# A change to a kernel

A Trainium2 kernel in raw Bass. Each change is traced through the code before it is run; then its result is given, and at the end why.

## The inputs

From the reference program:

~~~python
D_MODEL = 1024
BATCH = 1
SEQ = 256
DEPTH = 1
MIX_WIDTH = D_MODEL
ATT_HEADS = 8
ATT_HEAD_DIM = 64
ATT_W = ATT_HEADS * ATT_HEAD_DIM
ROPE_DIM = ATT_HEAD_DIM // 4
ROPE_THETA = 500000.0
MOBA_BLOCK = 256
MOBA_TOPK = 3
Q_BLOCK = 64
MLSTM_HEADS = 4
MLSTM_QK_DIM = 64
MLSTM_V_DIM = 128
ML_QK_W = MLSTM_HEADS * MLSTM_QK_DIM
ML_V_W = MLSTM_HEADS * MLSTM_V_DIM
MLSTM_CHUNK = 64
D_FF = 4 * D_MODEL
EPS = 1e-6
IN_SPLITS = (ATT_W, ATT_W, ATT_W, ML_QK_W, ML_QK_W, ML_V_W, ML_V_W, MLSTM_HEADS, MLSTM_HEADS)
IN_WIDTH = 3 * ATT_W + 2 * ML_QK_W + 2 * ML_V_W + 2 * MLSTM_HEADS
DEPTH_2 = 2
ATTN_HEADS = 4
HEAD_DIM = 64
ATTN_W = ATTN_HEADS * 2 * HEAD_DIM
ROT_DIM = HEAD_DIM // 4
Q_BLOCK_2 = 128
CONV_W = 512
CONV_K = 31
D_FF_2 = ((int(math.ceil(8 * D_MODEL / 3)) + 255) // 256) * 256
N_BRANCH = 2
Q_OFF = 0
K_OFF = Q_OFF + ATTN_W
V_OFF = K_OFF + ATTN_W
C_OFF = V_OFF + ATTN_W
G_OFF = C_OFF + 2 * CONV_W
N_IN = G_OFF + N_BRANCH * D_MODEL
N_MOD = 6
def setup_inputs(seed=0):
    out = dict(first_inputs(seed))
    for name, value in second_inputs(seed + 1).items():
        if name != "x":
            out[name + "_2"] = value
    return out
def setup_inputs(seed=0):
    import zlib
    import numpy as np
    out = dict(_drawn_inputs(seed))
    spreads = {}
    factors = {'b_igate': 28.357,
     'g_mlstm_out': 3.505,
     'g_mix_post': 3.405,
     'g_mlp_pre': 4.018,
     'g_mlp_post': 4.231,
     'ada_b_2': 3.423,
     'norm1_g_2': 8.0,
     'lambda_q1_2': 6.925,
     'lambda_k1_2': 5.012,
     'subln_g_2': 38.71,
     'dw_conv_b_2': 25.402,
     'conv_ln_g_2': 45.947,
     'conv_ln_b_2': 43.769,
     'norm2_g_2': 8.0,
     'final_g_2': 32.152,
     'lambda_q2_2': 2.698}
    for name, (base, spread) in spreads.items():
        noise = np.random.default_rng([zlib.crc32(name.encode()), seed]).standard_normal(out[name].shape)
        drawn = base * np.exp(spread * noise) if base else spread * noise
        out[name] = __import__('jax').numpy.asarray(drawn.astype(out[name].dtype))
    for name, factor in factors.items():
        out[name] = (out[name] * factor).astype(out[name].dtype)
    return out
~~~

## The kernel

This version passes the check below. Parts that the changes do not touch are left out, as marked.

~~~python
from contextlib import ExitStack
import numpy as np
import concourse.bass as bass
from concourse import mybir
F32 = mybir.dt.float32
F32R = mybir.dt.float32r
I32 = mybir.dt.int32
ALU = mybir.AluOpType
ACT = mybir.ActivationFunctionType
AX = mybir.AxisListType
P = 128
S = 256
TT = S // P
D = 1024
KD = D // P
GF = 512
GT = GF // P
CK = 4
RING = 3
LEAD = 2
EPS = 1e-6
EPS_SUB = 1e-5
QK = 64
# ... lines 24 to 32 stand in the diff
MH = 4
F0 = 32
LAYERS = 2
MODS = 48
ADA_W = D
ADA_T = ADA_W // P
ADA_GROUPS = MODS // ADA_T
# ... lines 40 to 46 left out
C_ID, C_ROT, C_ONE = 0, P, 2 * P
C_ADD, C_MUL, C_FREQ = 3 * P, 6 * P, 9 * P
C_ALL = 9 * P + 1
def constants():
# ... lines 51 to 53 left out
    half = QK // 8
# ... lines 55 to 72 left out
class Tally:
    def __init__(self):
        self.n = {}
    def __call__(self, name, by=1):
        self.n[name] = self.n.get(name, 0) + by
        return self.n[name]
    def seen(self, name):
        return self.n.get(name, 0)
class Own:
    def __init__(self, eng, sem, steps):
        self.eng, self.sem, self.steps, self.n, self.last = eng, sem, steps, Tally(), None
    def __call__(self, ins, name=None, value=None):
# ... lines 85 to 88 left out
    def settle(self):
        self.eng.wait_ge(self.sem(self.last[0]), self.last[1])
def plan(t):
    chunks, groups = [], {}
    def group(name, w, cols, tiles, start=0):
        _, ids = groups.setdefault(name, (len(groups), []))
        for k in range(start, tiles, CK):
            nk = min(CK, tiles - k)
            rows = w[k * P:(k + nk) * P, :]
            parts, at = [], 0
            for lo, n in cols:
                parts.append((at, n, rows[:, lo:lo + n].rearrange("(k p) f -> p k f", p=P)))
                at += n
            ids.append(len(chunks))
            chunks.append((nk, parts))
# ... lines 104 to 109 left out
    for n in range(8):
        group(("up", n), t["w_up"][0], [(n * GF, GF)], KD)
    for n in range(2):
        group(("down", n), t["w_down"][0], [(n * GF, GF)], 32)
# ... lines 114 to 121 stand in the diff
            for n in range(2):
                group((l, "out", n), t["w_out_2"][l], [(n * GF, GF)], start + CK, start)
        for n in range(11):
            group((l, "ffn", n), t["w_ffn_in_2"][l], [(n * 256, 256), (2816 + n * 256, 256)], KD)
# ... lines 126 to 128 left out
def two_blocks(nc, t, consts, out):
    chunks, groups = plan(t)
    NCH = len(chunks)
# ... lines 132 to 138 left out
    for window, count, share in stages:
# ... lines 140 to 152 left out
    for name, ap, tiles in srcs:
        pack[name] = (NROW, ap, tiles)
        NROW += tiles
    NMOD = LAYERS * MODS
    landed, count = [], [0] * RING
# ... lines 158 to 163 stand in the diff
        def ps(name, shape):
            return ctx.enter_context(nc.psum_tensor(name, shape, F32))
        sems = {}
        def sem(name):
            if name not in sems:
                sems[name] = nc.alloc_semaphore(name)
            return sems[name]
        mm = ps("mm", [P, 4, GF])
        pa = ps("pa", [P, GF])
        pv = [ps(f"pv{i}", [P, GF]) for i in range(3)]
        raw = sb("raw", [P, RING, CK, GF])
        hi = sb("hi", [P, RING, CK, GF], F32R)
        lo = sb("lo", [P, RING, CK, GF], F32R)
# ... lines 177 to 180 left out
        act_hi = sb("act_hi", [P, KD, S], F32R)
        act_lo = sb("act_lo", [P, KD, S], F32R)
        hf = sb("hf", [P, 4, S])
        sq = sb("sq", [P, KD, S])
        rstd = sb("rstd", [P, 2, S])
# ... lines 186 to 189 left out
        convw = sb("convw", [P, LAYERS * GT, TAPS])
        ca = sb("ca", [P, 2, KD])
        cols = sb("cols", [P, 40])
        small = sb("small", [P, 24])
        nlam = sb("nlam", [P, LAYERS])
# ... lines 195 to 229 left out
        mixB = ExitStack()
        qk2 = sb("qk2", [P, KD, S], on=mixB)
        v2 = sb("v2", [P, TT, GF], on=mixB)
        gates = sb("gates", [P, 16, S], on=mixB)
# ... lines 234 to 247 stand in the diff
        last.close()
        u_hi = sb("u_hi", [P, 32, S], F32R)
        u_lo = sb("u_lo", [P, 32, S], F32R)
        outf = ada_raw[:, 0:2].rearrange("p a (t s) -> p (a t) s", s=S)
        ident = cst[:, C_ID:C_ID + P]
        rot = cst[:, C_ROT:C_ROT + P]
        ones = cst[:, C_ONE:C_ONE + P]
        def pcols(name):
            at, _, tiles = pack[name]
            return parT[:, at:at + tiles]
# ... lines 258 to 262 left out
        def freed(name):
            g = groups[name][0]
            return f"group_free{g % 2}", g // 2 + 1
        fill_at = {0: 0, MH: 1}
        ahead_of_norm = [("out", 1), ("down", 1)] + [(l, stage, 1) for l in range(LAYERS) for stage in ("out", "down")]
        todoA = [(("in", 2), 1)] + [(("in", g), j) for g in (3, 4, 5) for j in range(2)]
        def todoB(l):
# ... lines 270 to 275 stand in the diff
            sp.dma_start(cst[:, 0:C_ADD], consts[:, 0:C_ADD]).then_inc(sem("squares_loaded"), 16)
            for half in range(2):
                f = slice(half * D // 2, (half + 1) * D // 2)
                for tt in range(TT):
                    sp.dma_start(xin[:, tt, f], t["x"][0, tt * P:tt * P + P, f]).then_inc(sem(f"x_loaded{half}"), 16)
            sp.dma_start(posi[0:1, 0:S], t["positions"]).then_inc(sem("pos_loaded"), 16)
            sp.dma_start(posi[0:1, S:2 * S], t["positions_2"]).then_inc(sem("pos_loaded"), 16)
            j = 0
            for c, (nk, parts) in enumerate(chunks):
                while j < pieces and ada_pos[j] + 3 == c:
                    i, k = j // ADA_P, j % ADA_P
                    if j >= ADA_RING:
                        sp.wait_ge(sem("ada_used"), j - ADA_RING + 1)
                    src = t["ada_w_2"][i // ADA_GROUPS, k * P:(k + 1) * P, i % ADA_GROUPS * ADA_W:(i % ADA_GROUPS + 1) * ADA_W]
# ... lines 290 to 296 stand in the diff
                    sp.dma_start(raw[:, c % RING, 0:nk, at:at + w], src).then_inc(sem(f"raw_loaded{c % RING}"), 16)
            for i in range(4):
                kh, tt = i // TT, i % TT
                sp.wait_ge(sem(f"out_ready{kh}"), tt + 1)
                f = slice(kh * GF, kh * GF + GF)
                sp.dma_start(out[0, tt * P:tt * P + P, f], outt[:, tt, f]).then_inc(sem("stored"), 16)
            sp.wait_ge(sem("stored"), 64)
        @block.tensor
        def _(pe):
            n = Tally()
            def bank(i):
                used = n.seen(f"bank{i}")
                n(f"bank{i}")
                if used:
                    pe.wait_ge(sem(f"bank{i}_free"), used)
# ... lines 312 to 336 stand in the diff
                    if ready and k % per == 0:
                        wait(ready)
                    ends = j == len(ids) - 1 and kk == nk - 1
# ... lines 340 to 354 stand in the diff
                if c in ada_at:
                    l, q = ada_at[c]
                    i = l * ADA_GROUPS + q
                    pe.wait_ge(sem("ada_used"), (i + 1) * ADA_P)
                    b = bank(2)
                    for f in range(ADA_T):
# ... lines 361 to 369 stand in the diff
                    wait("sq_ready")
                    for k in (2 * pair, 2 * pair + 1):
                        ins = pe.matmul(pa[:, 0:S], ones, sq[:, k, :], start=(k == 0), stop=(k == KD - 1))
                full(ins, "a")
            def keep_warm():
                pe.wait_ge(sem("bank1_free"), n.seen("bank1"))
                for _ in range(WARM):
                    pe.matmul(pv[1][:, 0:S], ident, cst[:, C_ID:C_ID + S], start=True, stop=True)
            def rope(qk, names="qk"):
                for name in names:
                    for j in range(2):
                        i = 2 * j
                        k = (0 if name == "q" else 4) + 2 * j
                        full(pe.matmul(bank(i)[:], rot, qk[:, k:k + 2, :], start=True, stop=True), i)
# ... lines 384 to 390 left out
            def turn(p):
                wait("probs_ready")
# ... lines 393 to 397 left out
            def apply_v(pt, v, f0, width, r0, last):
                pe.wait_ge(sem("bank1_free"), turned.pop(0))
                b = bank(2) if r0 == 0 else pv[2]
                o = b[r0:r0 + width, :]
                pe.matmul(o[:, 0:S], v[:, 0, f0:f0 + width], pt[:, 0:S], start=True, stop=False, skip_group_check=True)
                ins = pe.matmul(o[:, P:S], v[:, 1, f0:f0 + width], pt[:, S:3 * P], start=False, stop=True, skip_group_check=True)
                if last:
                    full(ins, 2)
            def head_squares():
                wait("hsq_ready")
                full(pe.matmul(bank("a")[:, 0:S], ones, sq[:, 0, :], start=True, stop=True), "a")
# ... lines 409 to 433 left out
            pe.wait_ge(sem(freed(("in", 0))[0]), freed(("in", 0))[1])
            rope(qk1, "q")
            chunk(("in", 1), 1, act_hi, act_lo)
            pe.wait_ge(sem(freed(("in", 1))[0]), freed(("in", 1))[1])
# ... lines 438 to 448 left out
            for i in range(UNITS + 1):
# ... lines 450 to 457 left out
                if u == 0:
                    pe.wait_ge(sem(freed(("in", 2))[0]), freed(("in", 2))[1])
# ... lines 460 to 466 left out
            for g in (3, 4):
                pe.wait_ge(sem(freed(("in", g))[0]), freed(("in", g))[1])
# ... lines 469 to 506 left out
            for l in range(LAYERS):
# ... lines 508 to 511 left out
                pe.wait_ge(sem(freed((l, "in", 0))[0]), freed((l, "in", 0))[1])
                rope(qk2, "q")
                chunk((l, "in", 1), 1, act_hi, act_lo)
                chunk((l, "in", 2), 0, act_hi, act_lo, token_major=True)
                pe.wait_ge(sem(freed((l, "in", 1))[0]), freed((l, "in", 1))[1])
                rope(qk2, "k")
# ... lines 518 to 552 stand in the diff
                sum_squares()
                keep_warm()
                for g in range(11):
                    product((l, "ffn", g), act_hi, act_lo, ready="act_ready" if g == 0 else None)
# ... lines 557 to 561 left out
            def turn_output(kh, to):
                wait("outf_ready", GT)
# ... lines 564 to 583 left out
        def _(act):
            a = Own(act, sem, "act_step")
            n = Tally()
            def wait(name, by=1):
                act.wait_ge(sem(name), n(name, by))
            def full(i):
# ... lines 590 to 596 stand in the diff
                    act.wait_ge(sem("mm_done"), c - RING + 1)
                nk = chunks[c][0]
                a(act.activation(hi[:, c % RING, 0:nk, :], raw[:, c % RING, 0:nk, :], ACT.Copy), "hi_done")
            def steps(name):
                for c in groups[name][1]:
                    split(c + LEAD)
            def complete(name):
                act.wait_ge(sem("mm_done"), groups[name][1][-1] + 1)
                return banks(name)
            def evacuate(name, dst, func=ACT.Copy, scale=1.0):
                a(act.activation(dst, complete(name), func, scale=scale), *freed(name))
# ... lines 608 to 612 left out
            def other(func):
                loaded[0] = None
                return func
            def rstd_from(width, eps, slot, n=S):
                log_tables()
                b = full("a")
                a(act.activation(rstd[:, slot, 0:n], b[:, 0:n], ACT.Ln, scale=1.0 / width, bias=small[:, eps:eps + 1]), "banka_free")
                a.settle()
                a(act.activation(rstd[:, slot, 0:n], rstd[:, slot, 0:n], ACT.Exp, scale=-0.5), "rstd_ready")
            def squares_of_x(ready="x_ready"):
                log_tables()
                for pair in range(KD // 2):
                    wait(ready)
                    k = slice(2 * pair, 2 * pair + 2)
                    a(act.activation(sq[:, k, :], x[:, k, :], ACT.Square), "sq_ready")
            def high_of_norm(src, shift=None):
                for k in range(KD):
                    wait("hf_ready")
                    bias = shift[:, k:k + 1] if shift is not None else 0.0
                    a(act.activation(act_hi[:, k, :], src(k), ACT.Identity, bias=bias), "act_hi_ready")
            def high(src, dst, ready, done, scale=1.0):
                wait(ready)
                a(act.activation(dst, src, ACT.Copy, scale=scale), done)
# ... lines 636 to 643 left out
            for r, ap, tiles in list(pack.values())[::2]:
                act.dma_start(rows[r:r + tiles, :], ap.rearrange("(r p) -> r p", p=P)).then_inc(sem("params_loaded"), 16)
            act.dma_start(adab[0:NMOD, :], t["ada_b_2"].rearrange("l (r p) -> (l r) p", p=P)).then_inc(sem("params_loaded"), 16)
            for lo_, hi_ in ((0, 16), (16, TAPS)):
                act.dma_start(cwr[lo_:hi_, :, :], t["dw_conv_w_2"][:, lo_:hi_].rearrange("l j o c -> j (l o) c")).then_inc(sem("conv_weights_loaded"), 16)
# ... lines 649 to 713 left out
            def post_norm(stage):
                log_tables()
                src = complete((stage, 0))
# ... lines 717 to 719 left out
                src = banks((stage, 1))
# ... lines 721 to 740 left out
            steps(("down", 0))
            steps(("down", 1))
            post_norm("down")
            for l in range(LAYERS):
# ... lines 745 to 796 stand in the diff
                for c in out_chunks(l):
                    split(c + LEAD)
                squares_of_x()
                rstd_from(D, 0, 0)
# ... lines 801 to 813 left out
        def _(pool):
            p = Own(pool, sem, "pool_step")
            for r, ap, tiles in list(pack.values())[1::2]:
                pool.dma_start(rows[r:r + tiles, :], ap.rearrange("(r p) -> r p", p=P)).then_inc(sem("more_params_loaded"), 16)
            pairs = lamr[:].rearrange("o (l c) i d -> o l c i d", c=2)
            for i, name in enumerate(("lambda_q1_2", "lambda_k1_2", "lambda_q2_2", "lambda_k2_2")):
                for l in range(LAYERS):
                    pool.dma_start(pairs[0:1, l, i // 2, i % 2, :], t[name][l:l + 1, :]).then_inc(sem("lam_loaded"), 16)
            p(pool.memset(wg[:, :, :], 0.0))
            p.settle()
            for r, col, bias in ((0, 3072, "b_igate"), (F0, 3072 + MH, "b_fgate")):
                pool.dma_start(wg[:, :, r:r + MH], t["w_in"][0, :, col:col + MH].rearrange("(k p) f -> p k f", p=P)).then_inc(sem("gate_weights_loaded"), 16)
                pool.dma_start(gbias[r:r + MH, :], t[bias].rearrange("o h -> h o")).then_inc(sem("gate_weights_loaded"), 16)
        @block.vector
        def _(dve):
            v = Own(dve, sem, "dve_step")
            n = Tally()
            def wait(name, by=1):
                dve.wait_ge(sem(name), n(name, by))
            def full(i):
                wait(f"bank{i}_full")
                return pv[i]
            def link(ins, name=None, value=None):
# ... lines 837 to 845 stand in the diff
            def ada_columns(c):
                if c not in ada_at:
                    return
                l, q = ada_at[c]
                mc = slice(l * MODS + q * ADA_T, l * MODS + (q + 1) * ADA_T)
                link(dve.tensor_tensor(modT[:, mc], full(2)[:, 0:ADA_T], adabT[:, mc], ALU.add), "bank2_free")
# ... lines 852 to 861 left out
            def advance(c):
                split(c + LEAD)
                ada_columns(c - 1)
                for j in range(pieces):
                    if ada_pos[j] == c:
                        ada_piece(j)
            def steps(name):
                for c in groups[name][1]:
                    advance(c)
            def complete(name):
                dve.wait_ge(sem("mm_done"), groups[name][1][-1] + 1)
                return banks(name)
            def low(src, d_hi, d_lo, hi_done, done, scale=None, shift=None):
                wait(hi_done)
                h = d_hi.bitcast(F32)
                if scale is not None:
                    ins = dve.scalar_tensor_tensor(out=d_lo, in0=src, scalar=scale, in1=h, op0=ALU.mult, op1=ALU.subtract)
                elif shift is not None:
                    ins = dve.scalar_tensor_tensor(out=d_lo, in0=src, scalar=shift, in1=h, op0=ALU.add, op1=ALU.subtract)
                else:
                    ins = dve.tensor_tensor(d_lo, src, h, ALU.subtract)
                v(ins, done)
            def normalise(gain, slot, dst, shift=None):
                wait("rstd_ready")
# ... lines 886 to 892 left out
                                               op0=ALU.mult, op1=ALU.mult), "hf_ready")
                    if k >= 2:
                        low_part(k - 2)
                low_part(KD - 2)
# ... lines 897 to 913 stand in the diff
                for q, (lo_, hi_) in enumerate(((0, P), (P, 3 * P))):
                    v(dve.tensor_tensor_reduce(out=s[:, i, lo_:hi_], in0=b[:, lo_:hi_], in1=cst[:, C_ADD + lo_:C_ADD + hi_], scale=-SCALE,
                                               scalar=FAR, op0=ALU.add, op1=ALU.min, accum_out=small[:, 2 + 2 * i + q:3 + 2 * i + q]),
                      "bank0_free" if q else None)
                v.settle()
                dve.sem_inc(sem("max_ready"), 1)
            def rope(qk, blk, names="qk"):
                for j in [j for j in range(4) if "qqkk"[j] in names]:
                    i = 2 * (j % 2)
                    b = full(i)
                    z = hf[:, 0:2, :]
                    k = slice(2 * j, 2 * j + 2)
                    sn = tabs[:, blk, 0:S].unsqueeze(1).to_broadcast([P, 2, S])
                    cs = tabs[:, blk, S:2 * S].unsqueeze(1).to_broadcast([P, 2, S])
                    v(dve.tensor_tensor(z, b[:].rearrange("p (a s) -> p a s", a=2), sn, ALU.mult), f"bank{i}_free")
                    link(dve.tensor_tensor(qk[:, k, :], qk[:, k, :], cs, ALU.mult))
                    link(dve.tensor_tensor(qk[:, k, :], qk[:, k, :], z, ALU.add), "rope_done")
# ... lines 931 to 942 left out
            for j in range(4):
# ... lines 944 to 947 left out
                dve.sem_inc(sem("x_tiles_ready"), 1)
# ... lines 949 to 953 left out
            dve.sem_inc(sem("c_loaded"), 1)
# ... lines 955 to 968 left out
            v(dve.tensor_scalar(convw[:], full(2)[:, 0:32 * LAYERS * GT].rearrange("p (i j) -> p i j", j=32)[:, :, 0:TAPS], 0.5, None, ALU.mult), "bank2_free")
# ... lines 970 to 985 left out
            link(dve.tensor_copy(nlam[:], full(2)[:, 0:LAYERS]), "bank2_free")
# ... lines 987 to 994 left out
            def probs(u, p):
                i = u % 2
                wait("exp_done", 2)
# ... lines 998 to 1000 left out
                v(dve.tensor_scalar(p[:, i, P:3 * P], p[:, i, P:3 * P], r[:, 1:2], None, ALU.mult), "probs_ready")
# ... lines 1002 to 1008 left out
            v(dve.tensor_scalar(gate[:, 1, :], b[F0:F0 + MH, 0:S], gbias[F0:F0 + MH, :], None, ALU.add), "bank2_free")
            v.settle()
            dve.sem_inc(sem("gates_biased"), 1)
            link(dve.memset(gate[:, 7, :], 0.0))
            for i in range(UNITS + 1):
# ... lines 1014 to 1024 left out
                if i >= 2 and i % 2 == 0:
                    h = i // 2 - 1
                    v(dve.tensor_copy(hf[:, h % 2, :], full(2)[:, 0:S]), "bank2_free")
                    v.settle()
                    dve.sem_inc(sem("of_ready"), 1)
            low_of_heads(UNITS // 2 - 1)
            link(dve.tensor_copy(acol[:].rearrange("p t h -> p (t h)"), full(0)[:, 0:8]), "bank0_free")
            def m_args(h):
                dve.wait_ge(sem("bank1_free"), UNITS + h + 1)
# ... lines 1034 to 1036 left out
            def m_weights(h):
# ... lines 1038 to 1042 left out
                dve.sem_inc(sem("mweights_ready"), 1)
            def m_out(h):
# ... lines 1045 to 1050 left out
                link(dve.tensor_tensor(hmA[:, i, :], b[:, 0:S], d, ALU.mult), "bank2_free")
                dve.sem_inc(sem("hm_ready"), 1)
            def m_final(h):
                i = h % 2
                wait("rstd_ready")
                link(dve.scalar_tensor_tensor(out=hf[:, 2 + i, :], in0=hmA[:, i, :], scalar=cols[:, 32 + h:33 + h], in1=rstd[:, i, :],
                                              op0=ALU.mult, op1=ALU.mult))
                dve.wait_ge(sem(freed(("in", 5))[0]), freed(("in", 5))[1])
# ... lines 1059 to 1073 left out
            def post_norm(stage, gain):
                wait("rstd_ready")
                n("half_done")
                for pair in range(KD // 2):
                    name = (stage, pair // 2)
                    src = complete(name)
# ... lines 1080 to 1100 left out
            def update(name, half, gain):
                src = banks(name)
                for f in range(GT):
# ... lines 1104 to 1111 left out
                    if f % 2:
                        v.settle()
                        dve.sem_inc(sem("x_ready"), 1)
            for l in range(LAYERS):
                mod = [modT[:, l * MODS + i * KD:l * MODS + (i + 1) * KD] for i in range(6)]
                gain1, gate1, gain2, gate2 = (cols[:, 8 * i:8 * i + 8] for i in range(4))
                v(dve.scalar_tensor_tensor(out=gain1, in0=mod[1], scalar=1.0, in1=pcols(("norm1", l)), op0=ALU.add, op1=ALU.mult))
# ... lines 1119 to 1208 stand in the diff
                for half in range(2):
                    update((l, "out", half), half, gate1)
                link(dve.scalar_tensor_tensor(out=gain2, in0=mod[4], scalar=1.0, in1=pcols(("norm2", l)), op0=ALU.add, op1=ALU.mult))
                normalise(gain2, 0, lambda k: hf[:, k % 4, :], shift=mod[3])
                for g in range(11):
                    steps((l, "ffn", g))
                    src = complete((l, "ffn", g))
                    wait("silu_gate_ready")
                    link(dve.tensor_tensor(sq[:, 4:6, :], sq[:, 0:2, :], src[:, 1, :].rearrange("p (a s) -> p a s", a=2), ALU.mult), *freed((l, "ffn", g)))
                    dve.sem_inc(sem("u_f32_ready"), 1)
# ... lines 1219 to 1228 left out
            wait("rstd_ready")
# ... lines 1230 to 1254 left out
~~~

## The check

Each version is built for the chip and then run in the instruction-level simulator with its race detector on. The run must end, and the outputs must be finite and agree with the reference within bounds. A version can fail by a data race, a semaphore race, a deadlock, NaN or inf, wrong values, a read of memory that it has not written, or a refusal by the build. The simulator fills memory that was never written with NaN and refuses most reads of bytes that still belong to an earlier tile.

## Change 1, to the kernel above

~~~diff
--- before.py
+++ after.py
@@ -24,9 +24,8 @@
 SCALE = QK ** -0.5
 ATTN_HEADS = 4
 FAR = 3e38
-TAPS_BEFORE, ROPE_AT, TAPS_AFTER = (13, 13, 9, 12, 7, 12), ("", "", "q", "", "k", ""), (0, 0, 2, 0, 2, 0)
-TAPS_PER_UNIT = 9
-CONV_END = 5
+TAPS_AT_IN = (5, 8, 8, 8, 8, 0, 8, 0)
+TAPS_IN_UNIT = (8, 8, 8, 8, 8, 8, 14, 14)
 UNITS = 8
 TAPS = 31
 WARM = 6
@@ -114,8 +113,8 @@
     for l in range(LAYERS):
         w = t["w_in_2"][l]
         for n in (3, 4, 0, 1, 2, 5, 6, 7, 8):
-            group((l, "in", n), w, [(n * GF, GF)], KD)
-        for branch, w_o in (("conv", t["w_conv_o_2"][l]), ("attn", t["w_attn_o_2"][l])):
+            group((l, "in", n), w, [((n + 3) * 256, 256), ((n + 5) * 256, 256)] if n in (3, 4) else [(n * GF, GF)], KD)
+        for branch, w_o in (("attn", t["w_attn_o_2"][l]), ("conv", t["w_conv_o_2"][l])):
             for n in range(2):
                 group((l, branch, n), w_o, [(n * GF, GF)], GT)
         for start in (0, CK):
@@ -158,6 +157,11 @@
     for c, (nk, parts) in enumerate(chunks):
         count[c % RING] += 16 * len(parts)
         landed.append(count[c % RING])
+    whole = [False] * NCH
+    for name, (_, ids) in groups.items():
+        for c in ids:
+            whole[c] = len(name) == 3 and name[1] in ("attn", "conv")
+    splits = list(np.cumsum([not w for w in whole]))
     with ExitStack() as ctx:
         def sb(name, shape, dt=F32, on=ctx):
             return on.enter_context(nc.sbuf_tensor(name, shape, dt))
@@ -234,14 +238,11 @@
         cu = sb("cu", [P, GT, S + TAPS - 1], on=mixB)
         cacc = sb("cacc", [P, GT, S], on=mixB)
         csq = sb("csq", [P, GT, S], on=mixB)
-        o_hi = sb("o_hi", [P, GT, S], F32R, on=mixB)
-        o_lo = sb("o_lo", [P, GT, S], F32R, on=mixB)
-        uc_hi = sb("uc_hi", [P, GT, S], F32R, on=mixB)
-        uc_lo = sb("uc_lo", [P, GT, S], F32R, on=mixB)
+        on = sb("on", [P, GT, S], on=mixB)
         sB = sb("sB", [P, 2, 3 * P], on=mixB)
         pB = sb("pB", [P, 2, 3 * P], on=mixB)
         ptB = sb("ptB", [P, 3 * P], on=mixB)
-        oB = sb("oB", [P, S], on=mixB)
+        oB = sb("oB", [P, 2, S], on=mixB)
         mixB.close()
         last = ExitStack()
         outt = sb("outt", [P, TT, D], on=last)
@@ -270,6 +271,7 @@
             return [((l, "in", g), j) for g in (5, 6, 7, 8) for j in range(2)]
         def out_chunks(l):
             return sorted(groups[(l, "out", 0)][1] + groups[(l, "out", 1)][1])
+        filled, heads_at = Tally(), []
         block = ctx.enter_context(nc.Block())
         @block.sync
         def _(sp):
@@ -290,7 +292,10 @@
                     sp.dma_start(ada_raw[:, j % ADA_RING, :], src).then_inc(sem(f"ada_loaded{j % ADA_RING}"), 16)
                     j += 1
                 if c >= RING:
-                    sp.wait_ge(sem("lo_done"), c - RING + 1)
+                    if whole[c - RING]:
+                        sp.wait_ge(sem("mm_done"), c - RING + 1)
+                    else:
+                        sp.wait_ge(sem("lo_done"), int(splits[c - RING]))
                 if c == 2:
                     sp.dma_start(cst[:, C_ADD:], consts[:, C_ADD:]).then_inc(sem("const_loaded"), 16)
                 for at, w, src in parts:
@@ -312,25 +317,37 @@
                 return pa if i == "a" else pv[i]
             def full(ins, i):
                 ins.then_inc(sem(f"bank{i}_full"), 1)
+                filled(i)
             def wait(name, by=1):
                 pe.wait_ge(sem(name), n(name, by))
-            def tile_products(b0, slot, kk, k, tiles, a_hi, a_lo, ends):
-                w_hi, w_lo = hi[:, slot], lo[:, slot]
+            def products(slot, acts):
+                if len(acts) == 1:
+                    return ((raw[:, slot], acts[0]),)
+                a_hi, a_lo = acts
+                return (hi[:, slot], a_hi), (hi[:, slot], a_lo), (lo[:, slot], a_hi)
+            def tile_products(b0, slot, kk, k, tiles, acts, ends):
+                pairs = products(slot, acts)
                 for f in tiles:
                     o = mm[:, b0 + f // 2, (f % 2) * S:(f % 2) * S + S]
                     fs = slice(f * P, f * P + P)
-                    for i, (w, a) in enumerate(((w_hi, a_hi), (w_hi, a_lo), (w_lo, a_hi))):
+                    for i, (w, a) in enumerate(pairs):
                         ins = pe.matmul(o, w[:, kk, fs], a[:, k, :], start=(k == 0 and i == 0 and f % 2 == 0),
-                                        stop=(ends and i == 2), skip_group_check=True)
+                                        stop=(ends and i == len(pairs) - 1), skip_group_check=True)
                 return ins
-            def chunk(name, j, a_hi, a_lo, token_major=False, ready=None, per=1):
+            def begin(name, j):
+                g, ids = groups[name]
+                c = ids[j]
+                if j == 0 and g >= 2:
+                    pe.wait_ge(sem(f"group_free{g % 2}"), g // 2)
+                if whole[c]:
+                    pe.wait_ge(sem(f"raw_loaded{c % RING}"), landed[c])
+                else:
+                    pe.wait_ge(sem("lo_done"), int(splits[c]))
+            def chunk(name, j, *acts, token_major=False, ready=None, per=1):
                 g, ids = groups[name]
                 c = ids[j]
                 nk = chunks[c][0]
-                if j == 0 and g >= 2:
-                    pe.wait_ge(sem(f"group_free{g % 2}"), g // 2)
-                pe.wait_ge(sem("lo_done"), c + 1)
-                w_hi, w_lo = hi[:, c % RING], lo[:, c % RING]
+                begin(name, j)
                 b0 = 2 * (g % 2)
                 for kk in range(nk):
                     k = CK * j + kk
@@ -340,15 +357,15 @@
                     if token_major:
                         for tt in range(TT):
                             tok = slice(tt * P, tt * P + P)
-                            for i, (a, w) in enumerate(((a_hi, w_hi), (a_lo, w_hi), (a_hi, w_lo))):
+                            for i, (w, a) in enumerate(products(c % RING, acts)):
                                 ins = pe.matmul(mm[:, b0 + tt, :], a[:, k, tok], w[:, kk, :], start=(k == 0 and i == 0),
                                                 stop=(ends and i == 2), skip_group_check=True)
                     elif not (name in ahead_of_norm and j == len(ids) - 1):
-                        ins = tile_products(b0, c % RING, kk, k, range(GT), a_hi, a_lo, ends)
+                        ins = tile_products(b0, c % RING, kk, k, range(GT), acts, ends)
                 if name in ahead_of_norm and j == len(ids) - 1:
                     for pair in range(2):
                         for kk in range(nk):
-                            ins = tile_products(b0, c % RING, kk, CK * j + kk, (2 * pair, 2 * pair + 1), a_hi, a_lo, kk == nk - 1)
+                            ins = tile_products(b0, c % RING, kk, CK * j + kk, (2 * pair, 2 * pair + 1), acts, kk == nk - 1)
                         if pair == 0:
                             ins.then_inc(sem("half_done"), 1)
                 ins.then_inc(sem("mm_done"), 1)
@@ -361,9 +378,9 @@
                         ins = pe.matmul(b[:, f:f + 1], ada_acc[:, i % 2, f * P:(f + 1) * P], ones[:, 0:1], start=(f == 0), stop=True,
                                         skip_group_check=True)
                     full(ins, 2)
-            def product(name, a_hi, a_lo, **kw):
+            def product(name, *acts, **kw):
                 for j in range(len(groups[name][1])):
-                    chunk(name, j, a_hi, a_lo, **kw)
+                    chunk(name, j, *acts, **kw)
             def sum_squares():
                 bank("a")
                 for pair in range(KD // 2):
@@ -518,35 +535,50 @@
                 chunk((l, "in", 2), 1, act_hi, act_lo, token_major=True)
                 wait("rope_done", 4)
                 scores(qk2, 0)
-                for i in range(UNITS + 2):
-                    if i == CONV_END + 2:
-                        wait("csq_ready")
-                        b = bank("a")
-                        for k in range(GT):
-                            ins = pe.matmul(b[:, 0:S], ones, csq[:, k, :], start=(k == 0), stop=(k == GT - 1))
-                        full(ins, "a")
-                    if i < UNITS:
-                        chunk(*todoB(l)[i], act_hi, act_lo)
-                    else:
-                        chunk((l, "conv", i - UNITS), 0, uc_hi, uc_lo, ready="uc_ready" if i == UNITS else None)
+                def heads_out(half, ks):
+                    name = (l, "attn", half)
+                    g, ids = groups[name]
+                    if 0 in ks:
+                        begin(name, 0)
+                    for k in ks:
+                        if half == 0:
+                            wait("o_ready")
+                        ins = tile_products(2 * (g % 2), ids[0] % RING, k, k, range(GT), (on,), k == GT - 1)
+                    if GT - 1 in ks:
+                        ins.then_inc(sem("mm_done"), 1)
+                def mean_of(src, i):
+                    b = bank(i)
+                    for k in range(GT):
+                        ins = pe.matmul(b[:, 0:S], ones, src[:, k, :], start=(k == 0), stop=(k == GT - 1))
+                    full(ins, i)
+                for i in range(UNITS):
+                    chunk(*todoB(l)[i], act_hi, act_lo)
                     if i + 1 < UNITS:
                         scores(qk2, i + 1)
-                    if i == CONV_END + 1:
-                        wait("conv_done", GT)
-                        b = bank(2)
-                        for k in range(GT):
-                            ins = pe.matmul(b[:, 0:S], ones, cacc[:, k, :], start=(k == 0), stop=(k == GT - 1))
-                        full(ins, 2)
                     if i % 2 == 0 and i >= 2:
                         if i == 2:
                             pe.wait_ge(sem(freed((l, "in", 2))[0]), freed((l, "in", 2))[1])
                         apply_v(ptB, v2, (i // 2 - 1) * P, P, 0, True)
-                    if i % 2 == 1 and i < UNITS:
+                        heads_at.append(filled.seen(2))
+                    if i % 2 == 1:
                         turn(pB[:, 1, :])
                     if i % 2 == 1 and i >= 3:
                         head_squares()
-                product((l, "attn", 0), o_hi, o_lo, ready="o_ready")
-                product((l, "attn", 1), o_hi, o_lo)
+                heads_out(0, (0, 1))
+                apply_v(ptB, v2, (ATTN_HEADS - 1) * P, P, 0, True)
+                heads_at.append(filled.seen(2))
+                wait("conv_done", GT)
+                mean_of(cacc, 2)
+                heads_out(0, (2,))
+                head_squares()
+                heads_out(1, (0,))
+                wait("csq_ready")
+                mean_of(csq, "a")
+                heads_out(1, (1, 2))
+                heads_out(0, (3,))
+                heads_out(1, (3,))
+                for half in range(2):
+                    chunk((l, "conv", half), 0, csq, ready=None if half else "uc_ready")
                 for j in range(2):
                     for half in range(2):
                         chunk((l, "out", half), j, act_hi, act_lo, ready=None if half else "mixed_split", per=2)
@@ -590,7 +622,7 @@
                 wait(f"bank{i}_full")
                 return pa if i == "a" else pv[i]
             def split(c):
-                if c >= NCH:
+                if c >= NCH or whole[c]:
                     return
                 act.wait_ge(sem(f"raw_loaded{c % RING}"), landed[c])
                 if c >= RING:
@@ -745,52 +777,54 @@
                 squares_of_x()
                 rstd_from(D, 0, 1)
                 high_of_norm(lambda k: hf[:, k % 4, :], shift=modT[:, l * MODS:l * MODS + KD])
-                steps((l, "in", 3))
-                evacuate((l, "in", 3), cu[:, :, TAPS - 1:])
-                steps((l, "in", 4))
-                evacuate((l, "in", 4), csq[:, :, :], other(ACT.Tanh), 0.5)
+                for part in range(2):
+                    name, k = (l, "in", 3 + part), slice(2 * part, 2 * part + 2)
+                    steps(name)
+                    src = complete(name)
+                    a(act.activation(cu[:, k, TAPS - 1:], src[:, 0, :].rearrange("p (a s) -> p a s", a=2), ACT.Copy))
+                    a(act.activation(csq[:, k, :], src[:, 1, :].rearrange("p (a s) -> p a s", a=2), other(ACT.Tanh), scale=0.5), *freed(name))
                 for g in (0, 1):
                     steps((l, "in", g))
                     evacuate((l, "in", g), qk2[:, 4 * g:4 * g + 4, :])
                 steps((l, "in", 2))
                 evacuate((l, "in", 2), v2[:, :, :])
                 exps(0, sB, pB)
-                for i in range(UNITS + 2):
-                    if i < UNITS:
-                        name, j = todoB(l)[i]
-                        split(groups[name][1][j] + LEAD)
-                    else:
-                        split(groups[(l, "conv", i - UNITS)][1][0] + LEAD)
+                def head_of(h):
+                    b = pv[2]
+                    act.wait_ge(sem("bank2_full"), heads_at[l * ATTN_HEADS + h])
+                    a(act.activation(sq[:, 0, :], b[:, 0:S], ACT.Square), "hsq_ready")
+                    if h >= 2:
+                        act.wait_ge(sem("o_ready"), l * ATTN_HEADS + h - 1)
+                    a(act.activation(oB[:, h % 2, :], b[:, 0:S], ACT.Copy), "bank2_free")
+                for i in range(UNITS):
+                    name, j = todoB(l)[i]
+                    split(groups[name][1][j] + LEAD)
+                    if i % 2 == 0:
+                        wait("r_ready")
+                        for q, (lo_, hi_) in enumerate(((0, P), (P, 3 * P))):
+                            a(act.activation(pB[:, 0, lo_:hi_], pB[:, 0, lo_:hi_], ACT.Copy, scale=small[:, 14 + q:15 + q]), "first_scaled")
                     if i + 1 < UNITS:
                         exps(i + 1, sB, pB)
-                    if i == CONV_END + 1:
-                        wait("centred")
-                        a(act.activation(csq[:, :, :], cacc[:, :, :], ACT.Square), "csq_ready")
                     if i % 2 == 0 and i >= 2:
-                        wait("o_f32_ready")
-                        a(act.activation(sq[:, 0, :], oB[:], ACT.Square), "hsq_ready")
-                    if i == CONV_END + 2:
-                        rstd_from(GF, 1, 1)
-                        for k in range(GT + 1):
-                            if k < GT:
-                                wait("ln_ready")
-                                silu_at = a(act.activation(csq[:, k, :], cacc[:, k, :], other(ACT.Silu), bias=pcols(("lnb", l))[:, k:k + 1]), "uc_f32_ready")
-                            if k:
-                                act.wait_ge(sem("uc_f32_ready"), silu_at - (k < GT))
-                                a(act.activation(uc_hi[:, k - 1, :], csq[:, k - 1, :], ACT.Copy), "uc_hi_ready")
-                    if i % 2 == 1 and i < UNITS:
+                        head_of(i // 2 - 1)
+                    if i % 2 == 1:
                         take_turned(ptB[:])
                     if i % 2 == 1 and i >= 3:
-                        h = (i - 3) // 2
-                        rstd_from(P, 1, h % 2)
-                    if i < UNITS and j == 1:
+                        rstd_from(P, 1, (i - 3) // 2 % 2)
+                    if j == 1:
                         g = name[2] - 5
                         evacuate(name, gates[:, 4 * g:4 * g + 4, :], other(ACT.Tanh), 0.5)
                         log_tables()
-                    if i % 2 == 1 and i >= 3:
-                        high(hf[:, h % 2, :], o_hi[:, h, :], "on_ready", "o_hi_ready")
+                head_of(ATTN_HEADS - 1)
+                wait("centred")
+                a(act.activation(csq[:, :, :], cacc[:, :, :], ACT.Square), "csq_ready")
+                rstd_from(P, 1, (ATTN_HEADS - 1) % 2)
+                rstd_from(GF, 1, 0)
+                for k in range(GT):
+                    wait("ln_ready")
+                    a(act.activation(csq[:, k, :], cacc[:, k, :], other(ACT.Silu), bias=pcols(("lnb", l))[:, k:k + 1]), "uc_ready")
                 for half in range(2):
-                    steps((l, "attn", half))
+                    steps((l, "conv", half))
                     for pair in (2 * half, 2 * half + 1):
                         k = slice(2 * pair, 2 * pair + 2)
                         high(gates[:, k, :], act_hi[:, k, :], "mixed_ready", "mixed_hi_ready", scale=0.5)
@@ -837,9 +871,9 @@
                 v(ins, name, value)
                 v.settle()
             def split(c):
-                if c >= NCH:
+                if c >= NCH or whole[c]:
                     return
-                dve.wait_ge(sem("hi_done"), c + 1)
+                dve.wait_ge(sem("hi_done"), int(splits[c]))
                 nk = chunks[c][0]
                 v(dve.tensor_tensor(lo[:, c % RING, 0:nk, :], raw[:, c % RING, 0:nk, :], hi[:, c % RING, 0:nk, :].bitcast(F32),
                                     ALU.subtract), "lo_done")
@@ -897,17 +931,16 @@
                 low_part(KD - 1)
                 v.settle()
             def conv_work(l):
-                for j in range(TAPS):
-                    for k in range(GT):
-                        w = convw[:, GT * l + k, j:j + 1]
-                        src = cu[:, k, j:j + S]
-                        name = "conv_done" if j == TAPS - 1 else f"conv_step{k}"
-                        if j == 0:
-                            v(dve.tensor_scalar(cacc[:, k, :], src, w, pcols(("convb", l))[:, k:k + 1], ALU.mult, ALU.add), name)
-                        else:
-                            dve.wait_ge(sem(f"conv_step{k}"), v.n.seen(f"conv_step{k}"))
-                            v(dve.scalar_tensor_tensor(out=cacc[:, k, :], in0=src, scalar=w, in1=cacc[:, k, :], op0=ALU.mult, op1=ALU.add), name)
-                        yield
+                for j, k in [(j, 2 * part + a) for part in range(2) for j in range(TAPS) for a in range(2)]:
+                    w = convw[:, GT * l + k, j:j + 1]
+                    src = cu[:, k, j:j + S]
+                    name = "conv_done" if j == TAPS - 1 else f"conv_step{k}"
+                    if j == 0:
+                        v(dve.tensor_scalar(cacc[:, k, :], src, w, pcols(("convb", l))[:, k:k + 1], ALU.mult, ALU.add), name)
+                    else:
+                        dve.wait_ge(sem(f"conv_step{k}"), v.n.seen(f"conv_step{k}"))
+                        v(dve.scalar_tensor_tensor(out=cacc[:, k, :], in0=src, scalar=w, in1=cacc[:, k, :], op0=ALU.mult, op1=ALU.add), name)
+                    yield
             def softmax_max(u, s):
                 b = full(0)
                 i = u % 2
@@ -1119,90 +1152,80 @@
                 link(dve.tensor_scalar(gate1, mod[2], 1.0, None, ALU.add))
                 normalise(gain1, 1, lambda k: hf[:, k % 4, :], shift=mod[0])
                 steps((l, "in", 3))
-                steps((l, "in", 4))
                 link(dve.memset(cu[:, :, 0:TAPS - 1], 0.0))
-                name, value = freed((l, "in", 4))
-                dve.wait_ge(sem(name), value)
-                u = cu[:, :, TAPS - 1:]
-                link(dve.scalar_tensor_tensor(out=u, in0=csq[:], scalar=1.0, in1=u, op0=ALU.add, op1=ALU.mult))
                 conv = conv_work(l)
+                def gated(part):
+                    name, value = freed((l, "in", 3 + part))
+                    dve.wait_ge(sem(name), value)
+                    k = slice(2 * part, 2 * part + 2)
+                    u = cu[:, k, TAPS - 1:]
+                    link(dve.scalar_tensor_tensor(out=u, in0=csq[:, k, :], scalar=1.0, in1=u, op0=ALU.add, op1=ALU.mult))
                 def taps(count):
                     for _ in range(count):
                         next(conv, None)
-                for c, before, name, after in zip(sum((groups[(l, "in", g)][1] for g in range(3)), []), TAPS_BEFORE, ROPE_AT, TAPS_AFTER):
-                    split(c + LEAD)
-                    taps(before)
-                    if name:
-                        rope(qk2, 1, name)
-                    taps(after)
+                for i, c in enumerate(sum((groups[(l, "in", g)][1] for g in (4, 0, 1, 2)), [])):
+                    if i in (5, 7):
+                        rope(qk2, 1, "q" if i == 5 else "k")
+                    advance(c)
+                    if i == 0:
+                        gated(0)
+                    taps(TAPS_AT_IN[i])
+                    if i == 2:
+                        gated(1)
                 softmax_max(0, sB)
-                def low_of_head(h):
-                    low(hf[:, h % 2, :], o_hi[:, h, :], o_lo[:, h, :], "o_hi_ready", "o_ready")
-                    v.settle()
+                def probs2(i):
+                    c = i % 2
+                    wait("exp_done", 2)
+                    r = small[:, 14 + 2 * c:16 + 2 * c]
+                    link(dve.reciprocal(r, small[:, 6 + 2 * c:8 + 2 * c]), None if c else "r_ready")
+                    if c:
+                        link(dve.tensor_scalar(r, r, nlam[:, l:l + 1], None, ALU.mult))
+                        wait("first_scaled", 2)
+                        for q, (lo_, hi_) in enumerate(((0, P), (P, 3 * P))):
+                            pc = pB[:, c, lo_:hi_]
+                            v(dve.scalar_tensor_tensor(out=pc, in0=pc, scalar=r[:, q:q + 1], in1=pB[:, 0, lo_:hi_], op0=ALU.mult, op1=ALU.add),
+                              "probs_ready" if q else None)
+                def head_normed(h):
+                    wait("rstd_ready")
+                    v(dve.scalar_tensor_tensor(out=on[:, h, :], in0=oB[:, h % 2, :], scalar=cols[:, 36 + l:37 + l], in1=rstd[:, h % 2, :],
+                                               op0=ALU.mult, op1=ALU.mult), "o_ready")
                 def gate_branch(branch, half):
                     at = (8 if branch == "conv" else 0) + 4 * half
                     g = gates[:, at:at + 4, :]
                     link(dve.scalar_tensor_tensor(out=g, in0=g, scalar=1.0, in1=complete((l, branch, half)).rearrange("p b (a s) -> p (b a) s", a=2),
                                                   op0=ALU.add, op1=ALU.mult), *freed((l, branch, half)))
-                for i in range(UNITS + 2):
-                    if i < UNITS:
-                        c = i % 2
-                        wait("exp_done", 2)
-                        r = small[:, 14 + 2 * c:16 + 2 * c]
-                        link(dve.reciprocal(r, small[:, 6 + 2 * c:8 + 2 * c]))
-                        if c:
-                            link(dve.tensor_scalar(r, r, nlam[:, l:l + 1], None, ALU.mult))
-                        for q, (lo_, hi_) in enumerate(((0, P), (P, 3 * P))):
-                            pc = pB[:, c, lo_:hi_]
-                            if c == 0:
-                                v(dve.tensor_scalar(pc, pc, r[:, q:q + 1], None, ALU.mult))
-                            else:
-                                v(dve.scalar_tensor_tensor(out=pc, in0=pc, scalar=r[:, q:q + 1], in1=pB[:, 0, lo_:hi_], op0=ALU.mult, op1=ALU.add),
-                                  "probs_ready" if q else None)
-                        v.settle()
-                        c = groups[todoB(l)[i][0]][1][todoB(l)[i][1]]
-                    else:
-                        c = groups[(l, "conv", i - UNITS)][1][0]
-                        advance(c)
+                for i in range(UNITS):
+                    name, j = todoB(l)[i]
+                    advance(groups[name][1][j])
+                    count = TAPS_IN_UNIT[i]
+                    taps(count // 2)
+                    probs2(i)
+                    taps(count - count // 2)
                     if i + 1 < UNITS:
                         softmax_max(i + 1, sB)
-                    if i == CONV_END + 1:
-                        link(dve.tensor_scalar(hf[:, 2, :], full(2)[:, 0:S], 1.0 / GF, None, ALU.mult), "bank2_free")
-                        link(dve.tensor_tensor(cacc[:], cacc[:], hf[:, 2:3, :].to_broadcast([P, GT, S]), ALU.subtract), "centred")
-                    if i % 2 == 0 and i >= 2:
-                        if i >= 4:
-                            low_of_head(i // 2 - 2)
-                        link(dve.tensor_copy(oB[:], full(2)[:, 0:S]), "bank2_free")
-                        dve.sem_inc(sem("o_f32_ready"), 1)
-                    if i < UNITS - 1:
-                        split(c + LEAD)
-                    if i <= CONV_END:
-                        taps(TAPS_PER_UNIT)
-                    if i == CONV_END + 2:
-                        wait("rstd_ready")
-                        for k in range(GT):
-                            v(dve.scalar_tensor_tensor(out=cacc[:, k, :], in0=cacc[:, k, :], scalar=pcols(("lng", l))[:, k:k + 1], in1=rstd[:, 1, :],
-                                                       op0=ALU.mult, op1=ALU.mult), "ln_ready")
-                        for k in range(GT):
-                            low(csq[:, k, :], uc_hi[:, k, :], uc_lo[:, k, :], "uc_hi_ready", "uc_ready")
-                        v.settle()
-                    if i == UNITS - 1:
-                        split(c + LEAD)
-                    if i % 2 == 1 and i >= 3:
-                        h = (i - 3) // 2
-                        wait("rstd_ready")
-                        v(dve.scalar_tensor_tensor(out=hf[:, h % 2, :], in0=oB[:], scalar=cols[:, 36 + l:37 + l], in1=rstd[:, h % 2, :],
-                                                   op0=ALU.mult, op1=ALU.mult), "on_ready")
-                    if i >= UNITS:
-                        gate_branch("conv", i - UNITS)
-                low_of_head(ATTN_HEADS - 1)
+                    if i % 2 == 0 and i >= 4:
+                        head_normed(i // 2 - 2)
+                taps(GT * TAPS)
+                head_normed(2)
+                n("bank2_full", ATTN_HEADS)
+                v.n("bank2_free", ATTN_HEADS)
+                link(dve.tensor_scalar(hf[:, 2, :], full(2)[:, 0:S], 1.0 / GF, None, ALU.mult), "bank2_free")
+                link(dve.tensor_tensor(cacc[:], cacc[:], hf[:, 2:3, :].to_broadcast([P, GT, S]), ALU.subtract), "centred")
+                head_normed(3)
+                wait("rstd_ready")
+                for k in range(GT):
+                    v(dve.scalar_tensor_tensor(out=cacc[:, k, :], in0=cacc[:, k, :], scalar=pcols(("lng", l))[:, k:k + 1], in1=rstd[:, 0, :],
+                                               op0=ALU.mult, op1=ALU.mult), "ln_ready")
                 for half in range(2):
-                    steps((l, "attn", half))
                     gate_branch("attn", half)
-                    pairs = [slice(2 * pair, 2 * pair + 2) for pair in (2 * half, 2 * half + 1)]
-                    for k in pairs:
+                for half in range(2):
+                    steps((l, "conv", half))
+                    gate_branch("conv", half)
+                    for pair in (2 * half, 2 * half + 1):
+                        k = slice(2 * pair, 2 * pair + 2)
                         v(dve.tensor_tensor(gates[:, k, :], gates[:, k, :], gates[:, 8 + k.start:8 + k.stop, :], ALU.add), "mixed_ready")
-                    for k in pairs:
+                    for pair in (2 * half, 2 * half + 1):
+                        k = slice(2 * pair, 2 * pair + 2)
                         low(gates[:, k, :], act_hi[:, k, :], act_lo[:, k, :], "mixed_hi_ready", "mixed_split", scale=0.5)
                 for c in out_chunks(l):
                     advance(c)
~~~

### Trace

1. Hunks in order.
 - Constants: `TAPS_AT_IN`, `TAPS_IN_UNIT`.
 - `plan`: column pairs for in 3 and 4; attn groups come before conv groups.
 - `whole` and `splits`: attn and conv chunks skip the hi/lo split.
 - SBUF: four split buffers go; `on` comes; `oB` gets two slots.
 - `filled`, `heads_at`.
 - SP: raw slot wait.
 - PE: `products`, `begin`, `chunk`, `heads_out`, `mean_of`, new unit loop (`mm`, `pv[2]`, `pa`).
 - ACT: `split`, evacuation of in 3/4, scaling of `pB[:,0]`, `head_of`, layer-norm tail.
 - DVE: `split`, conv order, `gated`, taps, `probs2`, `head_normed`, tail.

2. Columns. in 3 takes 1536..1791 and 2048..2303; in 4 takes 1792..2047 and 2304..2559. Bank b0 holds tiles f=0,1 (values) and b0+1 holds f=2,3 (gates). `src[:, 0, :]` goes to `cu[:, k]` and `src[:, 1, :]` to `csq[:, k]`, with k = 0:2, then 2:4. Two parts per chunk make `landed` rise by 32, which `len(parts)` counts. The mapping is right.

3. Ring counts. Call the tail chunks I7b, I8a, I8b, A0, A1, C0, C1, O0, O1. Loading C0 waits `lo_done` at the split number of I8b; C1 waits `mm_done` for A0; O0 for A1; O1 for C0. ACT `split(O0)` waits `mm_done` of A1. Could a skipped split shift a count? DVE waits `hi_done` at `splits[c]`, and PE waits `lo_done` at `splits[c]`, so both count only non-whole chunks. The removed attn steps would have split C0 and C1, which are whole; conv steps split O0 and O1. Each split is still issued once.

4. Removing `steps((l, "attn", half))` also removes `advance`, and `heads_out` has no `ada_at` branch. Could an ada position fall on A0 or A1? The lines that set `ada_pos` and `ada_at` are left out. The printed lines show no such position, so nothing is charged here, but this remains a residual risk.

5. PE accumulation. Does interleaving attn 0 and attn 1 disturb a group? Their group numbers are adjacent, so they use banks b0 = 0 and 2 in some order. `start` is true only for k=0, i=0, f even: one clear per bank, after which odd f overwrites on cleared bits. This agrees with the Trainium skill's PSUM page. `mm_done` rises for attn 0 in `heads_out(0,(3,))`, then attn 1, in chunk order. `begin` for attn 0 waits for in 7 freed, attn 1 for in 8 freed. Operands `raw`, `on` and `csq` are all fp32; the pair is legal and finer than the split form.

6. Early stage on DVE. Chunks i=0..7 are in 4, 0, 1, 2. `rope q` sits before i=5; PE needs in 1 j0 (i=4) first, whose split DVE issued at i=2. `rope k` sits before i=7; PE needs i=6, split at i=4. No cycle. `gated(0)` waits in 3 freed; ACT reaches that evacuation before it needs later splits. `gated(1)` at i=2 follows 5+8+8 = 21 taps, while part 0 has 62, so no tap reads `cu[:, 2:4]` ungated. The `cu` copy precedes the Tanh that signals; the Trainium skill's TensorE page gives ScalarE a strict FIFO. `memset` writes columns 0..29, disjoint from ACT's columns.

7. Taps total: 45 in the first stage plus 76 in units is 121 of 124; `taps(GT * TAPS)` drains the last three. Each tap after j=0 waits its own `conv_step{k}`. `conv_done` is issued four times per layer, matching `wait("conv_done", GT)`.

8. Softmax. Even unit: DVE waits two `exp_done`, writes r in `small[:,14:16]` and settles on `r_ready`; ACT waits it and scales `pB[:,0]` in two parts. Odd unit: DVE waits two `first_scaled` before reading. Could exps(2) overwrite `pB[:,0]` early? It needs `max_ready` from `softmax_max(2)`, issued after `probs2(1)` and settled. ACT's wait for `r_ready` precedes exps(1), but DVE sends it before `softmax_max(1)`, so no cycle. The Trainium skill's ScalarE page permits a [128,1] scale operand; whether the builder accepts it with Copy is not printed.

9. Heads. `heads_at` gets entries at i=2, 4, 6 and after the loop, four per layer, indexed `l * ATTN_HEADS + h`. The printed tensor body stands before the scalar body that consumes it; the printed fills go through `full`, which feeds `filled`. Bank 2 is freed by ACT four times, then by DVE for the mean. DVE's `n("bank2_full", 4)` and `v.n("bank2_free", 4)` make its next values plus five. PE refills only after `bank2_free` reaches its use count, so the increments form a chain. Does ACT's own lower tally mislead a settle? The next settle is in `rstd_from`, after `banka_free` replaces `last`.

10. `oB` slot reuse: head 2 at i=6 waits `o_ready` one, from `head_normed(0)` at DVE i=4; head 3 waits two, from i=6. Should a left-out producer also raise `o_ready`, head 2 is still ordered by `max_ready` for unit 6, and head 3 by the turn after `probs_ready` in unit 7. `rstd` slots alternate; slot 0 for the layer norm follows PE's third `o_ready` wait, hence `head_normed(2)`.

11. Tail cycle check. PE: attn k=0,1; apply head 3; wait `conv_done`; mean; attn k=2; squares of head 3; attn 1 k=0; wait `csq_ready`. DVE: last taps; head 2; centred; head 3. ACT: head 3 copy; wait centred; Square; rstd of head 3; rstd of conv. Head 2's rstd comes from ACT i=7. Bank a order is head 3, then conv, on both sides. All advance. Silu writes `csq` only after bank a is full, so PE's reads are over. DVE rewrites `cacc` only after the conv rstd, thus after Square read it. PE waits four `uc_ready` in conv 0; conv 1 follows on the same queue.

12. Gates and space. attn uses gates 0..7 and conv 8..15; `begin` ordered PE behind in 8's evacuation before attn 1, and conv follows. The mixed adds follow all branches of each half. SBUF in mixB drops 16 KiB and gains 4 + 1 KiB.

13. Weighing: no printed line gives a fault. The riskiest new access is ACT's copy into the recycled `oB` slot with shared `bank2_free`; `act.wait_ge(sem("o_ready"), ...)` and the tally corrections close it. Residual doubt sits in the left-out ada positions and in Copy with a pointer scale. The forecast is a pass.

Verdict before the run: it passes the check (chance of passing: 77 in 100).

### Result

The version passed the check. It also gave the right result on a Trainium2 chip.

## Why change 1 passed

A near version failed with a data race:

~~~text
RaceCondition: Single-core race (core 0)
READ(hf) without proper synchronization with prior op WRITE(hf) which is DVE instruction #557, but this READ is only synchronized with DVE instructions through #555.
Prior Instruction I-11638 : DVE TensorScalarPtr wait:S[bank2_full]>=27 out=[dt.float32@hf_set+512:[[1024, 128], [1, 256]]] in=[dt.float32@pv2_set:[[512, 128], [1, 256]], 0.001953125] op0=AluOpType.mult reverse0=False op1=AluOpType.bypass reverse1=False apply_transpose=False is_tensor_scalar_addr=False is_scalar_tensor_tensor=False is_tensor_tensor_scan=False negate_second_output=False  update:S[bank2_free]++1
[cut]
~~~

From that version to this one:

~~~diff
--- before.py
+++ after.py
@@ -1204,11 +1204,10 @@
                     if i + 1 < UNITS:
                         softmax_max(i + 1, sB)
-                    if i % 2 == 1 and i >= 3:
-                        n("bank2_full")
                     if i % 2 == 0 and i >= 4:
                         head_normed(i // 2 - 2)
                 taps(GT * TAPS)
                 head_normed(2)
-                n("bank2_full")
+                n("bank2_full", ATTN_HEADS)
+                v.n("bank2_free", ATTN_HEADS)
                 link(dve.tensor_scalar(hf[:, 2, :], full(2)[:, 0:S], 1.0 / GF, None, ALU.mult), "bank2_free")
                 link(dve.tensor_tensor(cacc[:], cacc[:], hf[:, 2:3, :].to_broadcast([P, GT, S]), ALU.subtract), "centred")
~~~

The easiest place to break is DVE's self-wait after the mean. `link` calls `v.settle()`, which waits on `v.last`, a semaphore and a value from DVE's own tally. The change moves four `bank2_free` increments per layer to ACT, in `head_of`. DVE's tally does not see them, so its value would be four too low in the first layer and a further four in the second. ACT's increments would already meet such a wait.

`v.n("bank2_free", ATTN_HEADS)` restores the value before `link(dve.tensor_scalar(hf[:, 2, :], ...), "bank2_free")`. The wait then needs DVE's own increment.

The near version lacks that line. Its message names DVE #557, the `TensorScalarPtr` from `pv2_set` to `hf_set+512` with factor 0.001953125 and `update:S[bank2_free]++1`, while the READ is ordered only through #555. The reader is likely the next `tensor_tensor`, which subtracts `hf[:, 2:3, :]` from `cacc`; the message does not name it. The `n("bank2_full")` edit is neutral: three skips at i = 3, 5, 7 plus one make the same four.

The deciding rule comes from the code: a settle whose value comes from a per-engine tally is sound only if that tally counts every earlier increment of that semaphore. The message confirms it. The Trainium skill's VectorE page adds that the DRAIN after each DVE op does not make a same-engine read-after-write safe.

The trace in hindsight. The forecast was right. Step 9 decided it: it found the move of four `bank2_free` increments to ACT and both DVE corrections. It tested a settle only on ACT, though, and never said that DVE's `link` settles on the corrected value, which is what the near version's race shows. Step 4 rested on the left-out `ada_pos` and `ada_at`, step 8 left open whether Copy takes a pointer scale, and step 10 supposed a left-out producer of `o_ready`. The pass settles the first two for this build and these inputs. The recounted figures hold: 45 + 76 = 121 of 124 taps, `o_ready` values one and two in the first layer, and 16 KiB removed against 4 + 1 KiB added.

To carry over. When increments of a shared semaphore move to another engine, check each remaining self-wait whose value comes from a per-engine tally, as well as the consumer's count of the matching full signal. A tally that omits the other engine's increments lets the settle pass before its own instruction is done.
